# A change to a kernel

A Trainium2 kernel in Tile. Each change is traced through the code before it is run; then its result is given, and at the end why.

## The inputs

From the reference program:

~~~python
D_MODEL = 1024
BATCH = 1
SEQ = 1024
DEPTH = 1
CHUNK = 64
SGU_BLOCK = 128
SGU_WIDTH = D_MODEL
SGU_GROUPS = 8
SGU_GROUP_DIM = SGU_WIDTH // SGU_GROUPS
RWKV_HEAD = 64
RWKV_WIDTH = D_MODEL
RWKV_HEADS = RWKV_WIDTH // RWKV_HEAD
DECAY_LORA = max(32, int(round(1.8 * D_MODEL ** 0.5 / 32)) * 32)
ICLR_LORA = max(32, int(round(1.8 * D_MODEL ** 0.5 / 32)) * 32)
GATE_LORA = max(32, int(round(0.6 * D_MODEL ** 0.8 / 32)) * 32)
D_FF = int(round(8 * D_MODEL / 3 / 128)) * 128
CONV_WIDTH = 3
LN_EPS = 1e-5
GN_EPS = 64e-5
ALPHA = (2.0 * DEPTH) ** 0.25
BETA = (8.0 * DEPTH) ** -0.25
SHIFT_W = 3 * RWKV_WIDTH + DECAY_LORA + ICLR_LORA + GATE_LORA
IN_COLS = 2 * SGU_WIDTH + SHIFT_W + 2 * D_MODEL
IN_SPLITS = [SGU_WIDTH, 2 * SGU_WIDTH, 2 * SGU_WIDTH + SHIFT_W]
RWKV_SPLITS = [RWKV_WIDTH, 2 * RWKV_WIDTH, 3 * RWKV_WIDTH, 3 * RWKV_WIDTH + DECAY_LORA,
               3 * RWKV_WIDTH + DECAY_LORA + ICLR_LORA]
_first_inputs = setup_inputs
~~~

The reference program's inputs, by name, type and shape:

~~~text
x: float32 [1, 1024, 1024]
ln_in_g: float32 [1024]
ln_in_b: float32 [1024]
w_in: float32 [1, 1024, 7456]
b_gate: float32 [1, 2048]
mu_shift: float32 [1, 3360]
sgu_ln_g: float32 [1, 1024]
sgu_ln_b: float32 [1, 1024]
w_s: float32 [1, 8, 128, 128]
b_s: float32 [1, 8, 128]
w0: float32 [1, 1024]
w2: float32 [1, 64, 1024]
a0: float32 [1, 1024]
a2: float32 [1, 64, 1024]
g2: float32 [1, 160, 1024]
k_k: float32 [1, 1024]
k_a: float32 [1, 1024]
r_k: float32 [1, 16, 64]
lnx_g: float32 [1, 1024]
lnx_b: float32 [1, 1024]
w_o: float32 [1, 1024, 1024]
ln1_g: float32 [1, 1024]
ln1_b: float32 [1, 1024]
w_up: float32 [1, 1024, 5376]
conv_w: float32 [1, 3, 2688]
conv_b: float32 [1, 2688]
w_down: float32 [1, 2688, 1024]
ln2_g: float32 [1, 1024]
ln2_b: float32 [1, 1024]
~~~

## The kernel

This version passes the check below. Parts that the changes do not touch are left out, as marked.

~~~python
from contextlib import ExitStack
import numpy as np
import concourse.bass as bass
from concourse import mybir
from concourse._compat import with_exitstack
from concourse.masks import make_identity
F32 = mybir.dt.float32
F32R = mybir.dt.float32r
AF = mybir.ActivationFunctionType
ALU = mybir.AluOpType
AX = mybir.AxisListType
P = 128
D = 1024
S = 1024
HT = 512
KT = 8
NCH = 8
NPAIR = 8
FF = 2688
NF = FF // P
GRP = 3
ALPHA = 2.0 ** 0.25
LN_EPS = 1e-5
GN_EPS = 64e-5
DECAY_C = float(np.exp(-0.5))
C_W0, C_A0, C_KK, C_KA, C_RK, C_LG, C_LB = (8 * i for i in range(7))
C_BGA, C_BGB, C_MUR, C_MUK, C_MUV = (56 + 8 * i for i in range(5))
C_MUL = 96
C_LNG, C_LNB, C_L1G, C_L1B = 99, 107, 115, 123
C_SLG, C_SLB = 131, 139
C_CW = 147
C_CB = C_CW + 3 * NF
NPAR = C_CB + NF
T_U, T_V, T_R, T_K, T_VAL, T_L, T_GA, T_GB = 0, 8, 16, 24, 32, 40, 43, 51
@with_exitstack
def hybrid_block(ctx: ExitStack, tc, x, w_in, pars, rows, bs, ws, lor, w_o, w_up, w_dn, out):
    nc = tc.nc
    V, A, G, T = nc.vector, nc.scalar, nc.gpsimd, nc.tensor
    const = ctx.enter_context(tc.tile_pool(name="const", bufs=1))
    dram = ctx.enter_context(tc.tile_pool(name="dram", bufs=1, space=bass.MemoryType.DRAM))
    tiny = ctx.enter_context(tc.tile_pool(name="tiny", bufs=4))
    xl_d = dram.tile([KT, P, D], F32, name="xl_d")
    v_d = dram.tile([KT, P, KT, P], F32, name="v_d")
    m_d = dram.tile([KT, P, S], F32, name="m_d")
    a_d = [dram.tile([64, 1040], F32, name=f"a_d{i}") for i in range(2)]
    y_d = [dram.tile([64, 1040], F32, name=f"y_d{i}") for i in range(2)]
    x_d = [dram.tile([64, 1040], F32, name=f"x_d{i}") for i in range(2)]
    ident = const.tile([P, P], F32, name="ident")
    make_identity(nc, ident)
    par = const.tile([P, NPAR], F32, name="par")
    nc.sync.dma_start(par, pars)
    omu = const.tile([P, 27], F32, name="omu")
    V.tensor_scalar(omu, par[:, C_MUR:C_MUR + 27], -1.0, 1.0, ALU.mult, ALU.add)
    oka = const.tile([P, 8], F32, name="oka")
    V.tensor_scalar(oka, par[:, C_KA:C_KA + 8], -0.5, 1.0, ALU.mult, ALU.add)
    hpar = const.tile([P, 40], F32, name="hpar")
    for i, b in enumerate((C_W0, C_A0, C_KA, C_BGA, C_BGB)):
        V.tensor_scalar(hpar[:, 8 * i:8 * i + 8], par[:, b:b + 8], 0.5, None, ALU.mult)
    eps_ln = const.tile([P, 1], F32, name="eps_ln")
    G.memset(eps_ln, LN_EPS)
    eps_gn = const.tile([P, 1], F32, name="eps_gn")
    G.memset(eps_gn, GN_EPS)
    tri = const.tile([P, P], F32, name="tri")
# ... lines 64 to 66 left out
    bones = const.tile([P, P], F32R, name="bones")
    V.tensor_copy(bones, tri)
    cm = const.tile([P, P], F32, name="cm")
    V.scalar_tensor_tensor(cm, tri, -1.0 / 64.0, ident, ALU.mult, ALU.add)
    ones = const.tile([P, P], F32, name="ones")
# ... lines 72 to 74 left out
        rs = slice(64 * q, 64 * q + 64)
        G.affine_select(out=tri[rs, 0:64], in_=tri[rs, 0:64], pattern=[[1, 64]], compare_op=ALU.is_gt,
                        fill=0.0, base=0, channel_multiplier=-1)
        G.affine_select(out=tri[rs, 64:128], in_=tri[rs, 64:128], pattern=[[1, 64]], compare_op=ALU.is_ge,
                        fill=0.0, base=0, channel_multiplier=-1)
    bmsk = const.tile([P, 64], F32, name="bmsk")
    G.memset(bmsk, 1.0)
    for q in range(2):
        rs = slice(64 * q, 64 * q + 64)
        G.affine_select(out=bmsk[rs].rearrange("p (b i) -> p b i", i=16), in_=bmsk[rs].rearrange("p (b i) -> p b i", i=16),
                        pattern=[[-16, 4], [0, 16]], compare_op=ALU.is_ge, fill=0.0, base=-16, channel_multiplier=1)
    smask = const.tile([P, P], F32, name="smask")
    G.memset(smask, 1.0)
    G.memset(smask.rearrange("p (c t) -> p c t", t=64)[:, :, 0:1], 0.0)
    def rstd_of(var, eps, scale=1.0, n=1, tag="rs"):
        s = tiny.tile([P, n], F32, name="rs_s", tag=tag + "s")
        A.activation(s, var, AF.Sqrt, bias=eps, scale=scale)
        r = tiny.tile([P, n], F32, name="rs_r", tag=tag + "r")
        V.reciprocal(r, s)
        return r
    def normalize(dst, src):
        st = tiny.tile([P, 2, 6], F32, name="ln_st")
        for q in range(2):
            V.bn_stats(st[:, q, :], src[:, q * HT:(q + 1) * HT])
        mv = tiny.tile([P, 2], F32, name="ln_mv")
        V.bn_aggr(mv, st)
        r = rstd_of(mv[:, 1:2], eps_ln)
        V.tensor_scalar(dst, src, mv[:, 0:1], r, ALU.subtract, ALU.mult)
    def layer_norm(dst, src, g_bc, b_bc):
        normalize(dst, src)
        V.tensor_tensor(dst, dst, g_bc, ALU.mult)
        G.tensor_tensor(dst, dst, b_bc, ALU.add)
    def split(hi, lo, raw, hi_eng="a", lo_eng="g"):
        if hi_eng == "a":
            A.copy(hi, raw)
        else:
            V.tensor_copy(hi, raw)
        (G if lo_eng == "g" else V).tensor_tensor(lo, raw, hi.bitcast(F32), ALU.subtract)
    def mm3(ps, lh, ll, rh, rl, first, last):
        T.matmul(ps, lh, rh, start=first, stop=False)
        T.matmul(ps, lh, rl, start=False, stop=False)
        T.matmul(ps, ll, rh, start=False, stop=last)
    def pool(name, bufs, space=None, side=None):
        kw = {} if space is None else {"space": space}
        return tc.tile_pool(name=name, bufs=bufs, side=side, reuse_waits="tile", **kw)
    PSUM = bass.MemoryType.PSUM
    st_w, st_s, st_t, st_m, st_l = (ExitStack() for _ in range(5))
    tpool = st_t.enter_context(pool("tpool", 1, side="right"))
    xh = [tpool.tile([P, KT, HT], F32R, name=f"xh{h}") for h in range(2)]
    xlo = [tpool.tile([P, KT, HT], F32R, name=f"xlo{h}") for h in range(2)]
    wp = st_w.enter_context(pool("wp", 2))
    sp = st_s.enter_context(pool("sp", 2))
    ps_m = st_m.enter_context(pool("ps_m", 2, PSUM))
    def load_w(t):
        wr = wp.tile([P, D], F32, name="wr", bufs=1)
        nc.sync.dma_start(wr, w_in[t])
        wh = wp.tile([P, D], F32R, name="wh")
        wl = wp.tile([P, D], F32R, name="wl")
        split(wh, wl, wr)
        return wh, wl
    def gemm(w, h, m=P):
        ps = ps_m.tile([P, HT], F32, name="ps")
        for k in range(KT):
            mm3(ps[0:m, :], w[0][:, k * P:k * P + m], w[1][:, k * P:k * P + m],
                xh[h][:, k, :], xlo[h][:, k, :], k == 0, k == KT - 1)
        return ps
    def shifted(pl, dst, ps, prev, mu, om, m=P):
        sh = pl.tile([P, HT + 1], F32, name="sh")
        if prev is None:
            G.memset(sh[0:m, 0:1], 0.0)
        else:
            G.tensor_copy(sh[0:m, 0:1], prev[0:m, :])
        A.mul(sh[0:m, 1:HT + 1], ps[0:m, :], mu[0:m])
        V.scalar_tensor_tensor(dst, ps[0:m, :], om[0:m], sh[0:m, 0:HT], ALU.mult, ALU.add)
        if prev is not None:
            return None
        cr = tiny.tile([P, 1], F32, name="shc")
        G.tensor_copy(cr[0:m, :], sh[0:m, HT:HT + 1])
        return cr
    lo_p = st_l.enter_context(pool("lora", 1))
    wst_w = lo_p.tile([P, S], F32R, name="wst_w")
    wst_a = lo_p.tile([P, S], F32R, name="wst_a")
    gd0 = lo_p.tile([P, S], F32, name="gd0")
    gd1 = lo_p.tile([96, S], F32R, name="gd1")
    wl_, prevs = [], [None] * 3
    def lora(i, h, ps):
        m = (P, P, 32)[i]
        hs = slice(h * HT, (h + 1) * HT)
        sl = gd0[:, hs] if i == 1 else aw.tile([m, HT], F32, name="gd")
# ... lines 164 to 171 left out
        lo = aw.tile([m, HT], F32, name="gdl")
        for rs, dst in parts:
            V.tensor_copy(dst[rs, hs], sl[rs])
            V.tensor_tensor(lo[rs], sl[rs], dst[rs, hs].bitcast(F32), ALU.subtract)
        mv_ = aw.tile([P, HT], F32, name="gdm")
# ... lines 177 to 186 left out
    with ExitStack() as st:
        aw = st.enter_context(pool("aw", 3))
        ps_t = st.enter_context(pool("ps_ta", 4, PSUM))
        def ln_norm(n):
            xt = aw.tile([P, D], F32, name="xt", bufs=6)
            nc.sync.dma_start(xt, x[n * P:(n + 1) * P, :])
            st_ = tiny.tile([P, 2, 6], F32, name="ln_st")
            for q in range(2):
                V.bn_stats(st_[:, q, :], xt[:, q * HT:(q + 1) * HT])
            mv = tiny.tile([P, 2], F32, name="ln_mv")
            V.bn_aggr(mv, st_)
            r = rstd_of(mv[:, 1:2], eps_ln)
            V.scalar_tensor_tensor(mv[:, 0:1], mv[:, 0:1], -1.0, r, ALU.mult, ALU.mult)
            A.activation(xt, xt, AF.Identity, bias=mv[:, 0:1], scale=r)
            nc.sync.dma_start(xl_d[n], xt)
            return xt
        def ln_spread(n, xt):
            h, off = n // 4, (n % 4) * P
            for q in range(2):
                pt = ps_t.tile([P, 4, P], F32, name="pt")
                xf = aw.tile([P, 4, P], F32, name="xf")
                for k in range(4):
                    kk = 4 * q + k
                    T.transpose(pt[:, k, :], xt[:, kk * P:(kk + 1) * P], ident)
                for k in range(4):
                    gk = par[:, C_LNG + 4 * q + k:C_LNG + 4 * q + k + 1]
                    bk_ = par[:, C_LNB + 4 * q + k:C_LNB + 4 * q + k + 1]
                    if q:
                        A.activation(xf[:, k, :], pt[:, k, :], AF.Identity, bias=bk_, scale=gk)
                    else:
                        V.tensor_scalar(xf[:, k, :], pt[:, k, :], gk, bk_, ALU.mult, ALU.add)
                dh = xh[h][:, 4 * q:4 * q + 4, off:off + P]
                V.tensor_copy(dh, xf)
                (G if q else V).tensor_tensor(xlo[h][:, 4 * q:4 * q + 4, off:off + P], xf, dh.bitcast(F32), ALU.subtract)
        SK = 2
# ... lines 222 to 234 left out
        zrow = aw.tile([64, 1040], F32, name="zrow", bufs=1)
# ... lines 236 to 239 left out
    with ExitStack() as st:
        ep = st.enter_context
# ... lines 242 to 244 left out
        sm = ep(pool("sm", 2))
        ps_p = ep(pool("ps_p", 3, PSUM))
        ps_c = ep(pool("ps_c", 2, PSUM))
        ps_y = ep(pool("ps_y", 1, PSUM))
        def ftile(tag="f", dt=F32):
            return fp.tile([P, HT], dt, name=tag, tag=tag, bufs={"f": 5, "ff": 2}[tag])
        def stile():
            return sp.tile([P, HT], F32, name="fs")
        vst = sp.tile([P, HT], F32, name="fv")[:, 0:6 * KT * KT].rearrange("p (n c s) -> p n c s", n=KT, c=KT)
        vmv = const.tile([P, KT, 2], F32, name="vmv")
        vrs = const.tile([P, KT], F32, name="vrs")
        gen = {}
        HD = (slice(0, 64), slice(64, 128))
        def c8(t):
            return t.rearrange("p (c t) -> p c t", t=64)
        def stage_g(p, nm):
            base, mc = {"k": (T_K, 1), "r": (T_R, 0), "v": (T_VAL, 2)}[nm]
            w = load_w(base + p)
            prev = None
            for h in range(2):
                ps = gemm(w, h)
                dst = b2p.tile([P, HT], F32, name="t_" + nm)
                prev = shifted(b1, dst, ps, prev, par[:, C_MUR + 8 * mc + p:C_MUR + 8 * mc + p + 1],
                               omu[:, 8 * mc + p:8 * mc + p + 1])
                gen[nm, p, h] = dst
            if nm == "v":
                raw = b1.tile([P, 3, P], F32, name="lraw")
                nc.sync.dma_start(raw, lor[p][:, 0:3, :])
                g0w = b2p.tile([P, P], F32, name="g0w")
                nc.sync.dma_start(g0w, lor[p][:, 3, :])
                wah = b1.tile([P, 2, P], F32R, name="wah")
                wal = b1.tile([P, P], F32R, name="wal")
                g1w = b2p.tile([96, P], F32R, name="g1w")
                V.tensor_copy(wah, raw[:, 0:2, :])
                for i in range(2):
                    V.tensor_tensor(wal[HD[i]], raw[HD[i], i, :], wah[HD[i], i, :].bitcast(F32), ALU.subtract)
                V.tensor_copy(g1w, raw[0:96, 2, :])
                V.tensor_tensor(g1w[64:96], raw[64:96, 2, :], g1w[64:96].bitcast(F32), ALU.subtract)
                gen["lw", p] = wah, wal, g0w, g1w
        def head_sum(ps, t):
            th, tl = ftile(dt=F32R), ftile(dt=F32R)
            A.copy(th, t)
            G.tensor_tensor(tl, t, th.bitcast(F32), ALU.subtract)
            T.matmul(ps, bones, th, start=True, stop=False)
            T.matmul(ps, bones, tl, start=False, stop=True)
        def stage_a(p, h):
# ... lines 291 to 296 left out
            pk = ps_p.tile([P, HT], F32, name="pp")
# ... lines 298 to 303 left out
            psw = ps_p.tile([P, HT], F32, name="pp")
            psa = ps_p.tile([P, HT], F32, name="pp")
# ... lines 306 to 316 left out
            gam = b2p.tile([P, NCH, 65], F32, name="gam")
# ... lines 318 to 321 left out
            ar = [b2p.tile([P, NCH, 2, 64], F32, name=f"ar{hd}") for hd in range(2)]
            bk = b1.tile([P, NCH, 2, 64], F32, name="bk")
# ... lines 324 to 335 left out
            nb = b2p.tile([P, NCH, 2, 64], F32, name="nb")
            for hd in range(2):
                rs = HD[hd]
                ot = HD[1 - hd]
                for q in range(2):
                    pg = ps_p.tile([P, 4, 2, 64], F32, name="pp")
# ... lines 342 to 352 left out
            bkt = b2p.tile([P, NCH, P], F32, name="bkt")
            for q in range(2):
                pb = ps_p.tile([P, 4, P], F32, name="pp")
# ... lines 356 to 358 left out
            sv = [b2p.tile([P, NCH, 64], F32, name=f"sv{hd}") for hd in range(2)]
            pv = ps_p.tile([P, NCH, 64], F32, name="pp")
# ... lines 361 to 369 left out
            psb = ps_p.tile([P, HT], F32, name="pp")
            head_sum(psb, bo)
            bv = b2p.tile([P, HT], F32, name="bv")
            V.tensor_tensor(bv, psb, v, ALU.mult)
            gen["u", p, h] = (ar, bkt, sv, nb, gam, bv)
        def stage_b(p, h):
            nb = gen["u", p, h][3]
            i = h
            da = b1.tile([64, 16, 16], F32, name="da")
            nc.sync.dma_start(da, a_d[i][:, 0:1024].rearrange("u (s t) -> u s t", t=64)[:, :, 0:16])
            yd = b1.tile([64, 16, 16], F32, name="yd")
            E = V
            E.tensor_copy(yd, da)
            E.memset(yd.rearrange("u s t -> u (s t)")[:, 0:256:17], 1.0)
            for s in range(1, 15):
                n = 15 - s
                tm = b1.tile([64, 64], F32, name="tm", bufs=2)
# ... lines 387 to 390 left out
            xd = b1.tile([64, 16, 16], F32, name="xd")
            E.tensor_copy(xd, yd.rearrange("u s t -> u t s"))
            y1 = b1.tile([P, NCH, 64], F32, name="iy")
            x1 = b1.tile([P, NCH, 64], F32, name="ix")
# ... lines 395 to 399 left out
            def prod(lhs, rhs):
                pr = ps_p.tile([P, NCH, 64], F32, name="pp")
                for c in range(NCH):
                    for rs in HD:
                        T.matmul(pr[rs, c, :], lhs[rs, c], rhs[rs, c], start=True, stop=True)
                return pr
            rw = b1.tile([P, NCH, 64], F32, name="ir")
            V.tensor_tensor(rw, prod(nb[:, :, 0, :], x1), bmsk.unsqueeze(1).to_broadcast([P, NCH, 64]), ALU.mult)
            y = y1
            for k in range(3):
                yn = (b2p if k == 2 else b1).tile([P, NCH, 64], F32, name="y3" if k == 2 else "ix")
                V.tensor_tensor(yn, prod(rw, y), y1, ALU.add)
                y = yn
            y3 = y
            gen["y3", p, h] = y3
        carry = {}
        def stage_chain(p, h):
            ar, bkt, sv, nb, gam, bv = gen["u", p, h]
            y3 = gen["y3", p, h]
            for hd in range(2):
                rs = HD[hd]
                if h == 0:
                    G.memset(sv[hd][rs, 0, :], 0.0)
                else:
                    G.tensor_copy(sv[hd][rs, 0, :], carry[p][rs, :])
            py = ps_y.tile([P, NCH, 64], F32, name="py")
            for c in range(NCH):
                lastc = h == 1 and c == NCH - 1
                px = ps_c.tile([P, 64], F32, name="pc")
                for hd in range(2):
                    T.matmul(px[HD[hd], :], ar[hd][:, c, 0, :], sv[hd][:, c, :], start=True, stop=True)
                xs = sm.tile([P, 64], F32, name="xs")
                V.tensor_copy(xs, px)
                for hd in range(2):
                    T.matmul(py[HD[hd], c, :], ar[hd][:, c, 1, :], sv[hd][:, c, :], start=True, stop=False)
                if not lastc:
                    sgm = sm.tile([P, 64], F32, name="sgm")
                    for hd in range(2):
                        rs = HD[hd]
                        G.tensor_scalar(sgm[rs, :], sv[hd][rs, c, :], gam[rs, c, 64:65], None, ALU.mult)
                pu = ps_c.tile([P, 64], F32, name="pc")
                for rs in HD:
                    T.matmul(pu[rs, :], y3[rs, c, :], xs[rs, :], start=True, stop=True)
                V.tensor_copy(sv[0][HD[0], c, :], pu[HD[0], :])
                V.tensor_copy(sv[1][HD[1], c, :], pu[HD[1], :])
                if not lastc:
                    pst = ps_c.tile([P, 64], F32, name="pc")
                    for hd in range(2):
                        T.matmul(pst[HD[hd], :], bkt[:, c, HD[hd]], sv[hd][:, c, :], start=True, stop=True)
                    if c == NCH - 1:
                        cr = sm.tile([P, 64], F32, name="cr", bufs=1)
                        carry[p] = cr
                        V.scalar_tensor_tensor(cr, pst, gam[:, c, 64:65], sgm, ALU.mult, ALU.add)
                    else:
                        for hd in range(2):
                            rs = HD[hd]
                            V.scalar_tensor_tensor(sv[hd][rs, c + 1, :], pst[rs, :], gam[rs, c, 64:65], sgm[rs, :],
                                                   ALU.mult, ALU.add)
                for hd in range(2):
                    rs = HD[hd]
                    T.matmul(py[rs, c, :], nb[rs, c, 1, :], sv[hd][rs, c, :], start=False, stop=True)
            yq = ftile("ff")
            A.activation(yq, py.rearrange("p c t -> p (c t)"), AF.Square)
            ssq = tiny.tile([P, NCH], F32, name="ssq")
            V.tensor_reduce(ssq, c8(yq), AX.X, ALU.add)
            rg = rstd_of(ssq, eps_gn, scale=1.0 / 64.0, n=NCH, tag="gn")
            yn = ftile("ff")
            V.tensor_tensor(c8(yn), py, rg.unsqueeze(2).to_broadcast([P, NCH, 64]), ALU.mult)
            gen["yn", p, h] = c8(yn)
        def stage_fin(p, h):
            yn, (_, _, g0w, g1w), bv = gen["yn", p, h], gen["lw", p], gen["u", p, h][5]
            pc = lambda base: par[:, base + p:base + p + 1]
            hs = slice(h * HT, (h + 1) * HT)
            pt = ps_p.tile([P, HT], F32, name="pp")
            for c in range(NCH):
                for rs in HD:
                    T.matmul(pt[rs, c * 64:c * 64 + 64], yn[rs, c, :], ident[rs, rs], start=True, stop=True)
            yf = ftile("ff")
            A.activation(yf, pt, AF.Identity, bias=pc(C_LB), scale=pc(C_LG))
            G.tensor_tensor(yf, yf, bv, ALU.add)
            psg = ps_p.tile([P, HT], F32, name="pp")
            T.matmul(psg, g0w, gd0[:, hs], start=True, stop=False)
            T.matmul(psg, g1w, gd1[:, hs], start=False, stop=True)
            yb = sp.tile([P, HT], F32, name="yb")
            V.tensor_tensor(yb, yf, psg, ALU.mult)
            gen["yb", p, h] = yb
        def stage_v(c):
            w = load_w(T_V + c)
            ps = [gemm(w, h) for h in range(2)]
            for h in range(2):
                tg = stile()
                A.activation(tg, ps[h], AF.Gelu)
                pt = ps_m.tile([P, 4, P], F32, name="ps")
# ... lines 493 to 499 left out
        def stage_vstat():
            for n in range(KT):
                V.bn_aggr(vmv[:, n, :], vst[:, n, :, :])
            A.activation(vrs, vmv[:, :, 1], AF.Sqrt, bias=eps_ln)
            V.reciprocal(vrs, vrs)
        def stage_u(p):
            wu = load_w(T_U + p)
            wst = sp.tile([P, P], F32, name="wst", bufs=1)
            nc.scalar.dma_start(wst, ws[p])
            bsb = sp.tile([P, P], F32, name="bsb", bufs=1)
            nc.scalar.dma_start(bsb, bs[p:p + 1, :].partition_broadcast(P))
            gus = []
            for h in range(2):
                pu = gemm(wu, h)
                gu = sp.tile([P, HT], F32, name="gu")
                A.activation(gu, pu, AF.Gelu)
                gus.append(gu)
            vts = []
            for h in range(2):
                vt = sp.tile([P, HT], F32, name="fv").rearrange("p (n c) -> p n c", c=P)
                nc.scalar.dma_start(vt, v_d[p][:, 4 * h:4 * h + 4, :])
                for n in range(4):
                    m = 4 * h + n
                    V.tensor_scalar(vt[:, n, :], vt[:, n, :], vmv[:, m, 0:1], vrs[:, m:m + 1], ALU.subtract, ALU.mult)
                vts.append(vt)
            gen["sgu", p] = gus, vts, wst, bsb
        def stage_z(p):
            gus, vts, wst, bsb = gen["sgu", p]
            pw = ps_m.tile([P, P], F32, name="ps")
            T.transpose(pw, wst, ident)
            wsT = sp.tile([P, P], F32, name="wst", bufs=1)
            A.copy(wsT[0:64, :], pw[0:64, :])
            A.copy(wsT[64:128, 64:128], pw[64:128, 64:128])
            G.memset(wsT[64:128, 0:64], 0.0)
            pr = ps_m.tile([P, P], F32, name="ps")
            T.matmul(pr, ones, wsT, start=True, stop=True)
            V.scalar_tensor_tensor(bsb, pr, par[:, C_SLB + p:C_SLB + p + 1], bsb, ALU.mult, ALU.add)
            for h in range(2):
                pz = ps_m.tile([P, 4, P], F32, name="ps")
                for n in range(4):
                    T.matmul(pz[:, n, :], vts[h][:, n, :], wsT, start=True, stop=True)
                z = stile()
                V.scalar_tensor_tensor(z.rearrange("p (n c) -> p n c", c=P), pz, par[:, C_SLG + p:C_SLG + p + 1],
                                       bsb.unsqueeze(1).to_broadcast([P, 4, P]), ALU.mult, ALU.add)
                G.tensor_tensor(gus[h], gus[h], z, ALU.mult)
        def stage_ga(p):
            gus = gen["sgu", p][0]
            wg = load_w(T_GA + p)
            for h in range(2):
                pg = gemm(wg, h)
                ga = stile()
                A.activation(ga, pg, AF.Tanh, bias=hpar[:, 24 + p:25 + p], scale=0.5)
                V.scalar_tensor_tensor(gus[h], ga, 1.0, gus[h], ALU.add, ALU.mult)
        def stage_gb(p):
            gus = gen["sgu", p][0]
            wb = load_w(T_GB + p)
            for h in range(2):
                pb = gemm(wb, h)
                gb = stile()
                A.activation(gb, pb, AF.Tanh, bias=hpar[:, 32 + p:33 + p], scale=0.5)
                V.scalar_tensor_tensor(gb, gb, 1.0, gen["yb", p, h], ALU.add, ALU.mult)
                V.tensor_tensor(gus[h], gus[h], gb, ALU.add)
                if p + 1 < NPAIR:
                    nc.scalar.dma_start(m_d[p][:, h * HT:(h + 1) * HT], gus[h])
            return gus
        NU = 2 * NPAIR
        for nm in "krv":
# ... lines 567 to 574 left out
        for u in range(NU):
# ... lines 576 to 592 left out
            else:
                stage_gb(p - 1)
            stage_fin(p, h)
            if h == 1 and p + 2 < NPAIR:
                stage_g(p + 2, "k")
                stage_g(p + 2, "r")
        stage_u(NPAIR - 1)
        stage_z(NPAIR - 1)
        stage_ga(NPAIR - 1)
        gus = stage_gb(NPAIR - 1)
    st_l.close()
    st_t.close()
    xp = ctx.enter_context(pool("xp", 1, side="right"))
    x1h = [xp.tile([P, KT, HT], F32R, name=f"x1h{h}") for h in range(2)]
    x1l = [xp.tile([P, KT, HT], F32R, name=f"x1l{h}") for h in range(2)]
    acc = [xp.tile([P, D], F32, name=f"acc{n}") for n in range(KT)]
    with ExitStack() as st:
        wop = st.enter_context(pool("wop", 1))
        ps_o = st.enter_context(pool("ps_o", 3, PSUM))
        ps_t = st.enter_context(pool("ps_to", 3, PSUM))
        woh = [wop.tile([P, D], F32R, name=f"woh{k}") for k in range(KT)]
        wol = [wop.tile([P, D], F32R, name=f"wol{k}") for k in range(KT)]
        for k in range(KT):
            wr = wop.tile([P, D], F32, name="wor", bufs=2)
            nc.sync.dma_start(wr, w_o[k * P:(k + 1) * P, :])
            split(woh[k], wol[k], wr, lo_eng="v" if k % 2 else "g")
        bx = [wop.tile([P, D], F32, name=f"bx{i}") for i in range(2)]
        for i in range(2):
            nc.scalar.dma_start(bx[i], rows[i:i + 1, :].partition_broadcast(P))
            A.mul(bx[i], bx[i], ALPHA)
        C7 = (KT - 1) * P
        for n in range(KT):
            h, off = n // 4, (n % 4) * P
            mr = wp.tile([P, KT, P], F32, name="wr", bufs=1)
            nc.sync.dma_start(mr[:, 0:KT - 1, :], m_d[0:KT - 1, :, n * P:(n + 1) * P].rearrange("k p t -> p k t"))
            mh = wp.tile([P, D], F32R, name="wh")
            ml = wp.tile([P, D], F32R, name="wl")
            split(mh[:, 0:C7], ml[:, 0:C7], mr.rearrange("p k t -> p (k t)")[:, 0:C7], lo_eng="v")
            split(mh[:, C7:D], ml[:, C7:D], gus[h][:, off:off + P], hi_eng="v", lo_eng="v")
            nc.scalar.dma_start(acc[n], xl_d[n])
            G.tensor_tensor(acc[n], acc[n], bx[0], ALU.mult)
            G.tensor_tensor(acc[n], acc[n], bx[1], ALU.add)
            for j in range(2):
                js = slice(j * HT, (j + 1) * HT)
                po = ps_o.tile([P, HT], F32, name="po")
                for k in range(KT):
                    ks = slice(k * P, (k + 1) * P)
                    mm3(po, mh[:, ks], ml[:, ks], woh[k][:, js], wol[k][:, js], k == 0, k == KT - 1)
                V.scalar_tensor_tensor(acc[n][:, js], po, 0.5, acc[n][:, js], ALU.mult, ALU.add)
            normalize(acc[n], acc[n])
            for q in range(2):
                pt = ps_t.tile([P, 4, P], F32, name="pt2")
                xf = wop.tile([P, 4, P], F32, name="xf2", bufs=2)
                for k in range(4):
                    kk = 4 * q + k
                    T.transpose(pt[:, k, :], acc[n][:, kk * P:(kk + 1) * P], ident)
                for k in range(4):
                    kk = 4 * q + k
                    A.activation(xf[:, k, :], pt[:, k, :], AF.Identity, bias=par[:, C_L1B + kk:C_L1B + kk + 1],
                                 scale=par[:, C_L1G + kk:C_L1G + kk + 1])
                dh = x1h[h][:, 4 * q:4 * q + 4, off:off + P]
                V.tensor_copy(dh, xf)
                V.tensor_tensor(x1l[h][:, 4 * q:4 * q + 4, off:off + P], xf, dh.bitcast(F32), ALU.subtract)
    st_m.close()
    st_s.close()
    st_w.close()
    with ExitStack() as st:
        ep = st.enter_context
        fw = ep(pool("fw", 2))
        fs = ep(pool("fs", 2))
        hp = ep(pool("hp", GRP + 1))
        ps_u = ep(pool("ps_u", 4, PSUM))
        ps_d = ep(pool("ps_d", 4, PSUM))
        def load2(src, nm, bufs):
            wr = fw.tile([P, D], F32, name="wr2")
            nc.sync.dma_start(wr, src)
            wh = fw.tile([P, D], F32R, name=nm + "h", bufs=bufs)
            wl = fw.tile([P, D], F32R, name=nm + "l", bufs=bufs)
            split(wh, wl, wr)
            return wh, wl
        def up(w, h):
            ps = ps_u.tile([P, HT], F32, name="pu")
            for k in range(KT):
                mm3(ps, w[0][:, k * P:(k + 1) * P], w[1][:, k * P:(k + 1) * P],
                    x1h[h][:, k, :], x1l[h][:, k, :], k == 0, k == KT - 1)
            return ps
        bc = [fs.tile([P, D], F32, name=f"bf{i}", bufs=1) for i in range(4)]
        for g in range(NF // GRP):
            hh, hl, wd = [], [], []
            for f in range(g * GRP, (g + 1) * GRP):
                wg = load2(w_up[f], "fu", 3)
                wv = load2(w_up[NF + f], "fu", 3)
                wd.append(load2(w_dn[f * P:(f + 1) * P, :], "fd", GRP))
                th = hp.tile([P, S], F32R, name="th")
                tl = hp.tile([P, S], F32R, name="tl")
                gb = fs.tile([P, S + 2], F32, name="gb", bufs=1)
                G.memset(gb[:, 0:2], 0.0)
                cw = lambda i: par[:, C_CW + i * NF + f:C_CW + i * NF + f + 1]
                ts = []
                for h in range(2):
                    pg = up(wg, h)
                    A.copy(gb[:, 2 + h * HT:2 + (h + 1) * HT], pg)
                    t0 = fs.tile([P, HT], F32, name="t0", bufs=3)
                    A.activation(t0, pg, AF.Identity, bias=par[:, C_CB + f:C_CB + f + 1], scale=cw(2))
                    V.scalar_tensor_tensor(t0, gb[:, 1 + h * HT:1 + (h + 1) * HT], cw(1), t0, ALU.mult, ALU.add)
                    V.scalar_tensor_tensor(t0, gb[:, h * HT:(h + 1) * HT], cw(0), t0, ALU.mult, ALU.add)
                    A.activation(t0, t0, AF.Gelu)
                    ts.append(t0)
                for h in range(2):
                    hs = slice(h * HT, (h + 1) * HT)
                    pv = up(wv, h)
                    V.tensor_tensor(ts[h], ts[h], pv, ALU.mult)
                    V.tensor_copy(th[:, hs], ts[h])
                    G.tensor_tensor(tl[:, hs], ts[h], th[:, hs].bitcast(F32), ALU.subtract)
                hh.append(th)
                hl.append(tl)
            if g == 0:
                for i in range(4):
                    nc.scalar.dma_start(bc[i], rows[2 + i:3 + i, :].partition_broadcast(P))
                for i in range(2):
                    A.mul(bc[i], bc[i], ALPHA)
                for n in range(KT):
                    V.tensor_tensor(acc[n], acc[n], bc[0], ALU.mult)
                    (V if n % 2 else G).tensor_tensor(acc[n], acc[n], bc[1], ALU.add)
            for n in range(KT):
                ns = slice(n * P, (n + 1) * P)
                for j in range(2):
                    js = slice(j * HT, (j + 1) * HT)
                    po = ps_d.tile([P, HT], F32, name="pd")
                    for i in range(GRP):
                        mm3(po, hh[i][:, ns], hl[i][:, ns], wd[i][0][:, js], wd[i][1][:, js], i == 0, i == GRP - 1)
                    V.tensor_tensor(acc[n][:, js], acc[n][:, js], po, ALU.add)
                if g == NF // GRP - 1:
                    layer_norm(acc[n], acc[n], bc[2], bc[3])
                    nc.sync.dma_start(out[n * P:(n + 1) * P, :], acc[n])
def _col_tiles(w):
    k, c = w.shape
    n = (c + P - 1) // P
    if n * P != c:
        w = np.concatenate([w, np.zeros((k, n * P - c), w.dtype)], 1)
    return np.ascontiguousarray(w.reshape(k // P, P, n, P).transpose(2, 1, 0, 3).reshape(n, P, (k // P) * P))
def _cols(v):
    v = np.asarray(v).reshape(-1)
    n = (v.size + P - 1) // P
    v = np.concatenate([v, np.zeros(n * P - v.size, v.dtype)])
    return v.reshape(n, P).T
def _layout(inp):
    g = {k: np.asarray(v) for k, v in inp.items()}
    w_in = g["w_in"][0]
# ... lines 742 to 749 left out
    rows = [g["ln_in_g"], g["ln_in_b"], g["ln1_g"][0], g["ln1_b"][0],
            g["ln2_g"][0], g["ln2_b"][0]]
    c = np.ascontiguousarray
    w2, a2, g2 = g["w2"][0], g["a2"][0], g["g2"][0]
    lor = np.stack([np.tile(w2, (2, 1)), np.tile(a2, (2, 1)), np.tile(g2[P:160], (4, 1)), g2[0:P]])
# ... lines 755 to 763 left out
        _col_tiles(c(g["w_up"][0])),
        c(g["w_down"][0]),
    ]
def kernel(**inputs):
# ... lines 768 to 772 left out
    for i, a in enumerate(_layout(inputs)):
        arrays[f"in_{i}_dram"] = a
        args.append(nc.dram_tensor(f"in_{i}_dram", a.shape, mybir.dt.from_np(a.dtype), kind="ExternalInput").ap())
    args.append(nc.dram_tensor("out_0_dram", (S, D), F32, kind="ExternalOutput").ap())
# ... lines 777 to 781 left out
~~~

## The check

Each version is built for the chip and then run in the instruction-level simulator with its race detector on. The run must end, and the outputs must be finite and agree with the reference within bounds. A version can fail by a data race, a semaphore race, a deadlock, NaN or inf, wrong values, a read of memory that it has not written, or a refusal by the build. The simulator fills memory that was never written with NaN and refuses most reads of bytes that still belong to an earlier tile. Tile gives a tile its slot at its first write; tiles of one tag take their slots in the order in which the code first writes them, while other ready work may be reordered; a deadlock over slots is found when the kernel is built. The race detector takes semaphore waits and drains, with what follows from them, as order. Queue order serves between TensorE's matmuls and transposes, except in the row-tile case below; on another engine it does not order a compute instruction's write after an earlier compute instruction's read, whatever the distance. It also counts as data races, when nothing orders them, two engines on one PSUM bank and 32-partition quadrant, reads included; two matmuls from different row tiles of one tiling mode into one bank and quadrant; and two Pool instructions in which different Q7 cores both read or both write the same 16 partitions, the cores being counted from each operand's start partition. A wait on an engine's compute instruction covers its earlier compute instructions. Most reads of SBUF or PSUM bytes last written under another tensor's name are refused, padding included.

## Change 1, to the kernel above

~~~diff
--- before.py
+++ after.py
@@ -92,18 +92,20 @@
         r = tiny.tile([P, n], F32, name="rs_r", tag=tag + "r")
         V.reciprocal(r, s)
         return r
-    def normalize(dst, src):
+    def ln_stats(src):
         st = tiny.tile([P, 2, 6], F32, name="ln_st")
         for q in range(2):
             V.bn_stats(st[:, q, :], src[:, q * HT:(q + 1) * HT])
         mv = tiny.tile([P, 2], F32, name="ln_mv")
         V.bn_aggr(mv, st)
-        r = rstd_of(mv[:, 1:2], eps_ln)
+        return mv, rstd_of(mv[:, 1:2], eps_ln)
+    def ln_scale(src):
+        mv, r = ln_stats(src)
+        V.scalar_tensor_tensor(mv[:, 0:1], mv[:, 0:1], -1.0, r, ALU.mult, ALU.mult)
+        return r, mv[:, 0:1]
+    def normalize(dst, src):
+        mv, r = ln_stats(src)
         V.tensor_scalar(dst, src, mv[:, 0:1], r, ALU.subtract, ALU.mult)
-    def layer_norm(dst, src, g_bc, b_bc):
-        normalize(dst, src)
-        V.tensor_tensor(dst, dst, g_bc, ALU.mult)
-        G.tensor_tensor(dst, dst, b_bc, ALU.add)
     def split(hi, lo, raw, hi_eng="a", lo_eng="g"):
         if hi_eng == "a":
             A.copy(hi, raw)
@@ -125,18 +127,20 @@
     wp = st_w.enter_context(pool("wp", 2))
     sp = st_s.enter_context(pool("sp", 2))
     ps_m = st_m.enter_context(pool("ps_m", 2, PSUM))
-    def load_w(t):
+    def load_w(t, src=None):
         wr = wp.tile([P, D], F32, name="wr", bufs=1)
-        nc.sync.dma_start(wr, w_in[t])
+        nc.sync.dma_start(wr, w_in[t] if src is None else src)
         wh = wp.tile([P, D], F32R, name="wh")
         wl = wp.tile([P, D], F32R, name="wl")
         split(wh, wl, wr)
         return wh, wl
-    def gemm(w, h, m=P):
-        ps = ps_m.tile([P, HT], F32, name="ps")
+    def gemm(w, h, m=P, xs=None, ps=None):
+        if ps is None:
+            ps = ps_m.tile([P, HT], F32, name="ps")
+        th, tl = (xh, xlo) if xs is None else xs
         for k in range(KT):
             mm3(ps[0:m, :], w[0][:, k * P:k * P + m], w[1][:, k * P:k * P + m],
-                xh[h][:, k, :], xlo[h][:, k, :], k == 0, k == KT - 1)
+                th[h][:, k, :], tl[h][:, k, :], k == 0, k == KT - 1)
         return ps
     def shifted(pl, dst, ps, prev, mu, om, m=P):
         sh = pl.tile([P, HT + 1], F32, name="sh")
@@ -190,14 +194,8 @@
         def ln_norm(n):
             xt = aw.tile([P, D], F32, name="xt", bufs=6)
             nc.sync.dma_start(xt, x[n * P:(n + 1) * P, :])
-            st_ = tiny.tile([P, 2, 6], F32, name="ln_st")
-            for q in range(2):
-                V.bn_stats(st_[:, q, :], xt[:, q * HT:(q + 1) * HT])
-            mv = tiny.tile([P, 2], F32, name="ln_mv")
-            V.bn_aggr(mv, st_)
-            r = rstd_of(mv[:, 1:2], eps_ln)
-            V.scalar_tensor_tensor(mv[:, 0:1], mv[:, 0:1], -1.0, r, ALU.mult, ALU.mult)
-            A.activation(xt, xt, AF.Identity, bias=mv[:, 0:1], scale=r)
+            r, nm = ln_scale(xt)
+            A.activation(xt, xt, AF.Identity, bias=nm, scale=r)
             nc.sync.dma_start(xl_d[n], xt)
             return xt
         def ln_spread(n, xt):
@@ -422,21 +420,23 @@
                     G.memset(sv[hd][rs, 0, :], 0.0)
                 else:
                     G.tensor_copy(sv[hd][rs, 0, :], carry[p][rs, :])
-            py = ps_y.tile([P, NCH, 64], F32, name="py")
+            py = ps_y.tile([P, NCH // 2, P], F32, name="py")
             for c in range(NCH):
                 lastc = h == 1 and c == NCH - 1
                 px = ps_c.tile([P, 64], F32, name="pc")
                 for hd in range(2):
                     T.matmul(px[HD[hd], :], ar[hd][:, c, 0, :], sv[hd][:, c, :], start=True, stop=True)
                 xs = sm.tile([P, 64], F32, name="xs")
-                V.tensor_copy(xs, px)
+                A.copy(xs, px)
+                yo = py[HD[c % 2], c // 2, :]
                 for hd in range(2):
-                    T.matmul(py[HD[hd], c, :], ar[hd][:, c, 1, :], sv[hd][:, c, :], start=True, stop=False)
+                    T.matmul(yo[:, HD[hd]], ar[hd][:, c, 1, :], sv[hd][:, c, :],
+                             start=c < 2 and hd == 0, stop=False)
                 if not lastc:
                     sgm = sm.tile([P, 64], F32, name="sgm")
                     for hd in range(2):
                         rs = HD[hd]
-                        G.tensor_scalar(sgm[rs, :], sv[hd][rs, c, :], gam[rs, c, 64:65], None, ALU.mult)
+                        A.mul(sgm[rs, :], sv[hd][rs, c, :], gam[rs, c, 64:65])
                 pu = ps_c.tile([P, 64], F32, name="pc")
                 for rs in HD:
                     T.matmul(pu[rs, :], y3[rs, c, :], xs[rs, :], start=True, stop=True)
@@ -455,25 +455,28 @@
                             rs = HD[hd]
                             V.scalar_tensor_tensor(sv[hd][rs, c + 1, :], pst[rs, :], gam[rs, c, 64:65], sgm[rs, :],
                                                    ALU.mult, ALU.add)
-                for hd in range(2):
-                    rs = HD[hd]
-                    T.matmul(py[rs, c, :], nb[rs, c, 1, :], sv[hd][rs, c, :], start=False, stop=True)
+                if c % 2:
+                    for hd in range(2):
+                        rs = HD[hd]
+                        for q in range(2):
+                            T.matmul(py[HD[q], c // 2, rs], nb[rs, c - 1 + q, 1, :], sv[hd][rs, c - 1 + q, :],
+                                     start=False, stop=c == NCH - 1 and hd == 1)
             yq = ftile("ff")
-            A.activation(yq, py.rearrange("p c t -> p (c t)"), AF.Square)
+            yf = py.rearrange("p c n -> p (c n)")
+            A.activation(yq, yf, AF.Square)
             ssq = tiny.tile([P, NCH], F32, name="ssq")
             V.tensor_reduce(ssq, c8(yq), AX.X, ALU.add)
             rg = rstd_of(ssq, eps_gn, scale=1.0 / 64.0, n=NCH, tag="gn")
             yn = ftile("ff")
-            V.tensor_tensor(c8(yn), py, rg.unsqueeze(2).to_broadcast([P, NCH, 64]), ALU.mult)
-            gen["yn", p, h] = c8(yn)
+            V.tensor_tensor(c8(yn), c8(yf), rg.unsqueeze(2).to_broadcast([P, NCH, 64]), ALU.mult)
+            gen["yn", p, h] = yn
         def stage_fin(p, h):
             yn, (_, _, g0w, g1w), bv = gen["yn", p, h], gen["lw", p], gen["u", p, h][5]
             pc = lambda base: par[:, base + p:base + p + 1]
             hs = slice(h * HT, (h + 1) * HT)
             pt = ps_p.tile([P, HT], F32, name="pp")
-            for c in range(NCH):
-                for rs in HD:
-                    T.matmul(pt[rs, c * 64:c * 64 + 64], yn[rs, c, :], ident[rs, rs], start=True, stop=True)
+            for i in range(4):
+                T.transpose(pt[:, i * P:(i + 1) * P], yn[:, i * P:(i + 1) * P], ident)
             yf = ftile("ff")
             A.activation(yf, pt, AF.Identity, bias=pc(C_LB), scale=pc(C_LG))
             G.tensor_tensor(yf, yf, bv, ALU.add)
@@ -525,17 +528,17 @@
             gen["sgu", p] = gus, vts, wst, bsb
         def stage_z(p):
             gus, vts, wst, bsb = gen["sgu", p]
-            pw = ps_m.tile([P, P], F32, name="ps")
+            pw = ps_p.tile([P, P], F32, name="pp")
             T.transpose(pw, wst, ident)
             wsT = sp.tile([P, P], F32, name="wst", bufs=1)
             A.copy(wsT[0:64, :], pw[0:64, :])
             A.copy(wsT[64:128, 64:128], pw[64:128, 64:128])
             G.memset(wsT[64:128, 0:64], 0.0)
-            pr = ps_m.tile([P, P], F32, name="ps")
+            pr = ps_p.tile([P, P], F32, name="pp")
             T.matmul(pr, ones, wsT, start=True, stop=True)
             V.scalar_tensor_tensor(bsb, pr, par[:, C_SLB + p:C_SLB + p + 1], bsb, ALU.mult, ALU.add)
             for h in range(2):
-                pz = ps_m.tile([P, 4, P], F32, name="ps")
+                pz = ps_p.tile([P, 4, P], F32, name="pp")
                 for n in range(4):
                     T.matmul(pz[:, n, :], vts[h][:, n, :], wsT, start=True, stop=True)
                 z = stile()
@@ -598,28 +601,40 @@
                 stage_g(p + 2, "r")
         stage_u(NPAIR - 1)
         stage_z(NPAIR - 1)
-        stage_ga(NPAIR - 1)
-        gus = stage_gb(NPAIR - 1)
     st_l.close()
-    st_t.close()
-    xp = ctx.enter_context(pool("xp", 1, side="right"))
-    x1h = [xp.tile([P, KT, HT], F32R, name=f"x1h{h}") for h in range(2)]
-    x1l = [xp.tile([P, KT, HT], F32R, name=f"x1l{h}") for h in range(2)]
-    acc = [xp.tile([P, D], F32, name=f"acc{n}") for n in range(KT)]
     with ExitStack() as st:
         wop = st.enter_context(pool("wop", 1))
         ps_o = st.enter_context(pool("ps_o", 3, PSUM))
         ps_t = st.enter_context(pool("ps_to", 3, PSUM))
-        woh = [wop.tile([P, D], F32R, name=f"woh{k}") for k in range(KT)]
-        wol = [wop.tile([P, D], F32R, name=f"wol{k}") for k in range(KT)]
-        for k in range(KT):
-            wr = wop.tile([P, D], F32, name="wor", bufs=2)
-            nc.sync.dma_start(wr, w_o[k * P:(k + 1) * P, :])
-            split(woh[k], wol[k], wr, lo_eng="v" if k % 2 else "g")
-        bx = [wop.tile([P, D], F32, name=f"bx{i}") for i in range(2)]
+        woh, wol = [None] * KT, [None] * KT
+        for nm in "raw l0 l1 l2 l3 xf h7 h0 h1 h2 h3 h4 l4 l5 l6 h5 l7 h6".split():
+            if nm == "raw":
+                raws = [wop.tile([P, D], F32, name="wor", bufs=4) for _ in range(4)]
+            elif nm == "xf":
+                xfs = [wop.tile([P, 4, P], F32, name="xf2", bufs=2) for _ in range(2)]
+            else:
+                (woh if nm[0] == "h" else wol)[int(nm[1])] = wop.tile([P, D], F32R, name="wo" + nm)
+        def load_wo(ks):
+            for k in ks:
+                wr = raws[k] if k < 4 else wop.tile([P, D], F32, name="wor", bufs=4)
+                nc.sync.dma_start(wr, w_o[k * P:(k + 1) * P, :])
+                split(woh[k], wol[k], wr, hi_eng="v" if k % 2 else "a", lo_eng="v" if k % 2 else "g")
+        L = NPAIR - 1
+        load_wo((0, 1))
+        load_wo((2, 3))
+        stage_ga(L)
+        load_wo((4, 5))
+        gus = stage_gb(L)
+        load_wo((6, 7))
+        bx = [wop.tile([P, D], F32, name="wor", bufs=4) for i in range(2)]
         for i in range(2):
             nc.scalar.dma_start(bx[i], rows[i:i + 1, :].partition_broadcast(P))
             A.mul(bx[i], bx[i], ALPHA)
+        st_t.close()
+        xp = ctx.enter_context(pool("xp", 1, side="right"))
+        x1h = [xp.tile([P, KT, HT], F32R, name=f"x1h{h}") for h in range(2)]
+        x1l = [xp.tile([P, KT, HT], F32R, name=f"x1l{h}") for h in range(2)]
+        acc = [xp.tile([P, D], F32, name=f"acc{n}") for n in range(KT)]
         C7 = (KT - 1) * P
         for n in range(KT):
             h, off = n // 4, (n % 4) * P
@@ -640,9 +655,12 @@
                     mm3(po, mh[:, ks], ml[:, ks], woh[k][:, js], wol[k][:, js], k == 0, k == KT - 1)
                 V.scalar_tensor_tensor(acc[n][:, js], po, 0.5, acc[n][:, js], ALU.mult, ALU.add)
             normalize(acc[n], acc[n])
+            if n == KT - 1:
+                wg0, wv0 = load_w(0, w_up[0]), load_w(0, w_up[NF])
+                up0 = [gemm(wg0, 0, xs=(x1h, x1l))]
             for q in range(2):
                 pt = ps_t.tile([P, 4, P], F32, name="pt2")
-                xf = wop.tile([P, 4, P], F32, name="xf2", bufs=2)
+                xf = xfs[q] if n == 0 else wop.tile([P, 4, P], F32, name="xf2", bufs=2)
                 for k in range(4):
                     kk = 4 * q + k
                     T.transpose(pt[:, k, :], acc[n][:, kk * P:(kk + 1) * P], ident)
@@ -653,15 +671,15 @@
                 dh = x1h[h][:, 4 * q:4 * q + 4, off:off + P]
                 V.tensor_copy(dh, xf)
                 V.tensor_tensor(x1l[h][:, 4 * q:4 * q + 4, off:off + P], xf, dh.bitcast(F32), ALU.subtract)
-    st_m.close()
+            if n == KT - 1:
+                up0.append(gemm(wv0, 0, xs=(x1h, x1l)))
     st_s.close()
-    st_w.close()
     with ExitStack() as st:
         ep = st.enter_context
         fw = ep(pool("fw", 2))
         fs = ep(pool("fs", 2))
         hp = ep(pool("hp", GRP + 1))
-        ps_u = ep(pool("ps_u", 4, PSUM))
+        ps_u = ep(pool("ps_u", 2, PSUM))
         ps_d = ep(pool("ps_d", 4, PSUM))
         def load2(src, nm, bufs):
             wr = fw.tile([P, D], F32, name="wr2")
@@ -670,18 +688,32 @@
             wl = fw.tile([P, D], F32R, name=nm + "l", bufs=bufs)
             split(wh, wl, wr)
             return wh, wl
-        def up(w, h):
-            ps = ps_u.tile([P, HT], F32, name="pu")
-            for k in range(KT):
-                mm3(ps, w[0][:, k * P:(k + 1) * P], w[1][:, k * P:(k + 1) * P],
-                    x1h[h][:, k, :], x1l[h][:, k, :], k == 0, k == KT - 1)
-            return ps
-        bc = [fs.tile([P, D], F32, name=f"bf{i}", bufs=1) for i in range(4)]
+        def up(w, h, own=False):
+            return gemm(w, h, xs=(x1h, x1l), ps=ps_u.tile([P, HT], F32, name="pu") if own else None)
+        def load_bc(i0):
+            bc = [fs.tile([P, D], F32, name=f"bf{i}", bufs=1) for i in range(2)]
+            for i in range(2):
+                nc.scalar.dma_start(bc[i], rows[i0 + i:i0 + i + 1, :].partition_broadcast(P))
+            return bc
+        def finish(n, bc):
+            mv, r = ln_stats(acc[n])
+            nm = tiny.tile([P, 1], F32, name="ln_nm", tag="rss")
+            V.scalar_tensor_tensor(nm, mv[:, 0:1], -1.0, r, ALU.mult, ALU.mult)
+            cut = HT if n < KT - 1 else 704
+            for j, js in enumerate((slice(0, cut), slice(cut, D))):
+                aj = acc[n][:, js]
+                if j or n < KT - 1:
+                    A.activation(aj, aj, AF.Identity, bias=nm, scale=r)
+                else:
+                    V.tensor_scalar(aj, aj, mv[:, 0:1], r, ALU.subtract, ALU.mult)
+                (G if j else V).tensor_tensor(aj, aj, bc[0][:, js], ALU.mult)
+                (V if n == KT - 1 and not j else G).tensor_tensor(aj, aj, bc[1][:, js], ALU.add)
+                nc.sync.dma_start(out[n * P:(n + 1) * P, js], aj)
         for g in range(NF // GRP):
             hh, hl, wd = [], [], []
             for f in range(g * GRP, (g + 1) * GRP):
-                wg = load2(w_up[f], "fu", 3)
-                wv = load2(w_up[NF + f], "fu", 3)
+                wg = load2(w_up[f], "fu", 2) if f else wg0
+                wv = load_w(0, w_up[NF + f]) if f else wv0
                 wd.append(load2(w_dn[f * P:(f + 1) * P, :], "fd", GRP))
                 th = hp.tile([P, S], F32R, name="th")
                 tl = hp.tile([P, S], F32R, name="tl")
@@ -690,7 +722,7 @@
                 cw = lambda i: par[:, C_CW + i * NF + f:C_CW + i * NF + f + 1]
                 ts = []
                 for h in range(2):
-                    pg = up(wg, h)
+                    pg = up(wg, h, True) if f or h else up0[0]
                     A.copy(gb[:, 2 + h * HT:2 + (h + 1) * HT], pg)
                     t0 = fs.tile([P, HT], F32, name="t0", bufs=3)
                     A.activation(t0, pg, AF.Identity, bias=par[:, C_CB + f:C_CB + f + 1], scale=cw(2))
@@ -700,20 +732,21 @@
                     ts.append(t0)
                 for h in range(2):
                     hs = slice(h * HT, (h + 1) * HT)
-                    pv = up(wv, h)
+                    pv = up(wv, h) if f or h else up0[1]
                     V.tensor_tensor(ts[h], ts[h], pv, ALU.mult)
                     V.tensor_copy(th[:, hs], ts[h])
                     G.tensor_tensor(tl[:, hs], ts[h], th[:, hs].bitcast(F32), ALU.subtract)
                 hh.append(th)
                 hl.append(tl)
             if g == 0:
-                for i in range(4):
-                    nc.scalar.dma_start(bc[i], rows[2 + i:3 + i, :].partition_broadcast(P))
+                bc = load_bc(2)
                 for i in range(2):
                     A.mul(bc[i], bc[i], ALPHA)
                 for n in range(KT):
                     V.tensor_tensor(acc[n], acc[n], bc[0], ALU.mult)
                     (V if n % 2 else G).tensor_tensor(acc[n], acc[n], bc[1], ALU.add)
+            if g == NF // GRP - 1:
+                bc = load_bc(4)
             for n in range(KT):
                 ns = slice(n * P, (n + 1) * P)
                 for j in range(2):
@@ -723,8 +756,9 @@
                         mm3(po, hh[i][:, ns], hl[i][:, ns], wd[i][0][:, js], wd[i][1][:, js], i == 0, i == GRP - 1)
                     V.tensor_tensor(acc[n][:, js], acc[n][:, js], po, ALU.add)
                 if g == NF // GRP - 1:
-                    layer_norm(acc[n], acc[n], bc[2], bc[3])
-                    nc.sync.dma_start(out[n * P:(n + 1) * P, :], acc[n])
+                    finish(n, bc)
+    st_m.close()
+    st_w.close()
 def _col_tiles(w):
     k, c = w.shape
     n = (c + P - 1) // P
~~~

### Trace

1. The hunks, in order.
- `ln_stats`, `ln_scale`, `normalize` refactored; `layer_norm` removed; tags ln_st, ln_mv, rss, rsr.
- `load_w` gains `src`; `gemm` gains `xs`, `ps`.
- `ln_norm` calls `ln_scale`.
- `stage_chain`: `py` becomes [128,4,128], one bank. Partitions are chunk parity, columns are head. `start=c < 2 and hd == 0`. `xs` and `sgm` move to ScalarE.
- The `nb` matmuls run in pairs at odd c; `stage_fin` uses four transposes.
- `stage_z`: PSUM tiles move from ps_m to ps_p, tag pp.
- Output phase: `wop` opens before `tpool` closes; tag wor has 4 bufs and also holds `bx`; `xp` opens later.
- n=7: `wg0`, `wv0` in wp, `up0` in ps_m; `xfs`.
- FFN: ps_m and wp stay open, ps_u is 2, fu is 2 bufs, bf0/bf1 are reloaded, `finish` puts `nm` in tag rss.

2. Refactor. `ln_scale` returns `r` and −mean·r, which are the operands the old `ln_norm` gave to the activation. The values do not change.

3. Written-bits of `py`. Does each sum start clean? The Trainium skill, PSUM — Partial Sum Buffer, states that a starting matmul clears the bits of the whole bank on the quadrants it writes, and that other matmuls overwrite where the bit is clear.
- c=0, hd=0: start, quadrants 0-1 cleared, columns 0-63 written. hd=1: columns 64-127 overwritten.
- c=1, hd=0: start on partitions 64-127, quadrants 0-1 untouched. The four `nb` matmuls then add on columns 0-127 of both halves.
- c=4: columns 256-383, bits clear, overwritten; added to at c=5.
- c=7: columns 384-511; all 128×512 words are written.
The deferred read `sv[hd][rs, c - 1 + q, :]` still holds the `pu` copy, since later trips write only indices c and c+1. The sums are the intended ones.

4. Row tiles into `py`. The line is `T.matmul(py[HD[q], c // 2, rs], nb[rs, c - 1 + q, 1, :], sv[hd][rs, c - 1 + q, :], start=False, ...)`. The Trainium skill, TensorE: Matmul & The Clock Gate, states that the row tile follows the operands' start partition and the column tile follows the output's. All four matmuls have K=64, M=64, one tiling mode. At c=1:
- hd0 q0: row 0, partitions 0-63, columns 0-63
- hd0 q1: row 0, partitions 64-127, columns 0-63
- hd1 q0: row 64, partitions 0-63, columns 64-127
- hd1 q1: row 64, partitions 64-127, columns 64-127
Before the change, `py[rs, c, :]` kept row 0 on quadrants 0-1 and row 64 on quadrants 2-3. Now both row tiles write all four quadrants of the one bank.
Does a wait lie between hd0 q1 and hd1 q1? hd0 q1 needs `V.tensor_copy(sv[0][HD[0], c, :], pu[HD[0], :])`. hd1 q1 needs `V.tensor_copy(sv[1][HD[1], c, :], pu[HD[1], :])`. Those copies wait on the `pu` matmuls, which precede hd0 q1, so that wait covers nothing later. No printed line puts another engine's access to `py` between the two; `A.activation(yq, yf, AF.Square)` follows the loop. Only queue order remains, and the check excludes it across row tiles. The PSUM page adds that software must synchronise different row tiles on one bank, and that disjoint columns still collide. The same pattern recurs at c=3, 5 and 7. This is a data race, first at p=0, h=0, c=1.

5. Norm and transpose. `c8(yf)` group index is 2·i+hd, 8 groups, which matches `ssq` [128,8] and `rg`. The transpose gives `pt[hd·64+v, i·128 + parity·64 + t]`, the old layout. The operands are fp32 SBUF with a PSUM output, and `yn` is fully written by the `tensor_tensor` line.

6. Engine moves. `A.copy(xs, px)` reads PSUM, which ScalarE may do; `px` has no other reader. `A.mul(sgm[rs, :], sv[hd][rs, c, :], gam[rs, c, 64:65])` takes a pointer scalar on the same partitions. VectorE's overwrite of `sv[..., c, :]` is a write after read on a tracked tile, as it was with GpSimd.

7. PSUM banks. Main phase 2+3+2+1 = 8. Output phase ps_m 2 + 3 + 3 = 8. FFN ps_m 2 + ps_u 2 + ps_d 4 = 8. `pw`, `pr`, `pz` each have their reader directly after, so three pp slots turn over. The call order of the stages and stage_a are partly left out.

8. Slots: can any tag lock?
- wor, 4 slots: raws 0-3, then k=4..7 each follow a finished `split`; `bx` take the slots of k=4,5. The name list holds h0-h7 and l0-l7, and `load_wo` writes all eight k before the first `mm3`.
- wh/wl, 2 slots: `wg0` follows `mh` of n=6, `wv0` follows `mh` of n=7, whose matmuls come before `normalize`. `wv` of f=1 waits for `up(wg, 1, True)` of f=0; f=2 waits for `wv0`'s last gemm. All are earlier in the code.
- ps, 2 slots: `up0[0]` and `up0[1]` hold both. f=0, h=1 gate uses ps_u (`own=True`). `up(wv, 1)` needs the slot of `up0[0]`, which is freed by the h=0 copy and activation.
- `up0` reads `x1h[0]`, `x1l[0]`, complete after n=3.
- bf0/bf1: last read at g=0, reloaded from rows 4, 5 (ln2) at g=6.
- rss, 4 slots: two tiles per `finish`.
No cycle forms.

9. SBUF. Output-phase peak: wp 20 KiB, sp 17, wop 64+16+4 = 84, xp 96, together 222,208 B. const is about 4,736 B and tiny 1,152 B with 32-byte padding, giving 228,096 B against 229,376 B. This exceeds the 208 KiB figure. The passing `wop` was 64+8+8+4 = 84 KiB with the same neighbours, so the real limit admits this sum. With `tpool` (64) in place of `xp` the sum is smaller. FFN: wp 20, xp 96, fw 48, fs about 18, hp 32 = 214 KiB, below 217. The pool order stays nested: sp closes before wp, and `xp` replaces `tpool` on the right.

10. `finish`. For n=0..6, columns 0-511 and 512-1023 each get scale `r` and bias `nm`. For n=7, columns 0-703 use `mv` and `r` on VectorE; `mv` is unmodified because `nm` is a separate tile. Columns 704-1023 use ScalarE. Gain, bias and the store cover every column, and the GpSimd operands all start at partition 0.

11. Weighing. Steps 7 to 9 give no refusal or deadlock at build from the printed lines, although space has at most about 1.3 KB of margin. Steps 3, 5 and 10 give correct values. In step 4 no data dependency forces a wait between the two matmuls, and the pair is met in the first `stage_chain`. The forecast is a data race on the `py` bank between row tile 0 and row tile 64.

Verdict before the run: it fails with a data race (chance of passing: 12 in 100).

### Result

The version failed with a data race.

~~~text
PsumBankConflict: PSUM bank conflict (core 0): PE WRITE(py_1803) and the earlier PE WRITE(py_1803) both use PSUM bank 7, partitions 64-95, and nothing orders them: the earlier instruction is PE instruction #886 and engine PE is only synchronized with PE instructions through #874. PSUM collision: two Tensor Engine matmuls from different row tiles (stationary operands at SBUF partitions 0 and 64, tiling mode 64x64) write the same PSUM bank quadrant (partitions 64-127 and 64-127) without ordering. The PE array runs different row tiles of one tiling mode concurrently; on trn2 this is NRT error 1004 (PSUM_COLLISION) at 4 or more fp32 columns per matmul and silently wrong sums at 1-2 columns.
Prior Instruction I-1845 :  PE Matmult out=[dt.float32@py_1803_set+32768:[[512, 64], [1, 64]]] in=[dt.float32@sv0_1036_set+64:[[512, 64], [1, 64]], dt.float32@nb_992_set+192:[[1024, 64], [1, 64]]] start_tensor_calc=False stop_tensor_calc=False tile_size=(64, 64) tile_position=(0, 64)  update:S[PE_49]+=3
Current Instruction I-1847 :  PE Matmult out=[dt.float32@py_1803_set+32832:[[512, 64], [1, 64]]] in=[dt.float32@sv1_1037_set+32832:[[512, 64], [1, 64]], dt.float32@nb_992_set+65728:[[1024, 64], [1, 64]]] start_tensor_calc=False stop_tensor_calc=False tile_size=(64, 64) tile_position=(64, 64) 
~~~

## Trying a fix

Step 4 of the trace found this fault. `py_1803` is `py`; I-1845 is the `nb` matmul hd0 q1 and I-1847 is hd1 q1, both on partitions 64-127 of bank 7. PE had waited only through #874, not for #886.

~~~diff
--- before.py
+++ after.py
@@ -243,5 +243,5 @@
         sm = ep(pool("sm", 2))
         ps_p = ep(pool("ps_p", 3, PSUM))
-        ps_c = ep(pool("ps_c", 2, PSUM))
+        ps_c = ep(pool("ps_c", 1, PSUM))
         ps_y = ep(pool("ps_y", 1, PSUM))
         def ftile(tag="f", dt=F32):
@@ -421,5 +421,5 @@
                 else:
                     G.tensor_copy(sv[hd][rs, 0, :], carry[p][rs, :])
-            py = ps_y.tile([P, NCH // 2, P], F32, name="py")
+            py = [ps_y.tile([P, NCH // 2, 64], F32, name=f"py{hd}") for hd in range(2)]
             for c in range(NCH):
                 lastc = h == 1 and c == NCH - 1
@@ -429,8 +429,7 @@
                 xs = sm.tile([P, 64], F32, name="xs")
                 A.copy(xs, px)
-                yo = py[HD[c % 2], c // 2, :]
                 for hd in range(2):
-                    T.matmul(yo[:, HD[hd]], ar[hd][:, c, 1, :], sv[hd][:, c, :],
-                             start=c < 2 and hd == 0, stop=False)
+                    T.matmul(py[hd][HD[c % 2], c // 2, :], ar[hd][:, c, 1, :], sv[hd][:, c, :],
+                             start=c < 2, stop=False)
                 if not lastc:
                     sgm = sm.tile([P, 64], F32, name="sgm")
@@ -460,14 +459,16 @@
                         rs = HD[hd]
                         for q in range(2):
-                            T.matmul(py[HD[q], c // 2, rs], nb[rs, c - 1 + q, 1, :], sv[hd][rs, c - 1 + q, :],
-                                     start=False, stop=c == NCH - 1 and hd == 1)
+                            T.matmul(py[hd][HD[q], c // 2, :], nb[rs, c - 1 + q, 1, :], sv[hd][rs, c - 1 + q, :],
+                                     start=False, stop=c == NCH - 1)
             yq = ftile("ff")
-            yf = py.rearrange("p c n -> p (c n)")
-            A.activation(yq, yf, AF.Square)
+            for hd in range(2):
+                A.activation(c8(yq)[:, hd:NCH:2, :], py[hd], AF.Square)
             ssq = tiny.tile([P, NCH], F32, name="ssq")
             V.tensor_reduce(ssq, c8(yq), AX.X, ALU.add)
             rg = rstd_of(ssq, eps_gn, scale=1.0 / 64.0, n=NCH, tag="gn")
             yn = ftile("ff")
-            V.tensor_tensor(c8(yn), c8(yf), rg.unsqueeze(2).to_broadcast([P, NCH, 64]), ALU.mult)
+            for hd in range(2):
+                V.tensor_tensor(c8(yn)[:, hd:NCH:2, :], py[hd],
+                                rg[:, hd:NCH:2].unsqueeze(2).to_broadcast([P, NCH // 2, 64]), ALU.mult)
             gen["yn", p, h] = yn
         def stage_fin(p, h):
~~~

Each head's row tile now writes its own bank, so no wait is needed between them. The main phase keeps 2 + 3 + 1 + 2 = 8 banks, and SBUF does not grow. One `pc` slot suffices because `px`, `pu` and `pst` are each read before the next is written. Groups 2i+hd keep the old layout for `ssq` and the transposes. Risks are the stepped slices and a later fault in the output phase, whose space margin is small. Chance of passing: 77 in 100.

The patched version passed the check.

The pass confirms that one bank per head removes the conflict, and shows no second fault; the patched version was not run on a chip. The patch cures the fault without a wait between the two row tiles. It gives up the second `pc` slot, the single bank for `py`, and the single square and scaling instructions over both heads. That nothing left out needs a second `ps_c` slot was a guess, which the pass bears out.

## Why change 1 failed

The Trainium skill, PSUM — Partial Sum Buffer, gives the rule: matmuls of different row tiles of one tiling mode on one bank and quadrant need synchronisation from software. The check does not take queue order as that synchronisation. Before the change, `py[rs, c, :]` tied the output half to the row tile, so the two row tiles never met in a quadrant.

A chip would be harmed too: that page reports error 1004 at four or more fp32 columns, and these matmuls write 64.

The trace in hindsight. The forecast of the trace was right, and step 4 decided it. One sentence of step 8 is false as written: `stage_ga(L)` and `stage_gb(L)` reach `mm3` through `gemm` before the last `load_wo`, so all eight k are written only before the first `mm3` that reads `woh`. Its conclusion stands.

The "p=0, h=0" of step 4 rested on the left-out call order; the message confirms only c=1. Step 7's bank count and step 9's space sum assumed that the left-out lines add nothing, and step 9 inferred the limit from the passing kernel.

The failing version was built and reached the simulator, which settles the space and slot doubts of steps 7 to 9 for it. The patched version keeps the four transposes and `finish` and passed, which supports steps 5 and 10 in the simulator. It supports step 3 only in part, since each head now has its own bank and its own starting matmuls.

To carry over. When a change re-lays a PSUM accumulator so that the output partitions no longer follow the operands' start partition, list row tile and quadrants for each matmul. Two row tiles of one tiling mode on one bank and quadrant need a semaphore wait or a drain between them, even on disjoint columns; otherwise give each row tile its own bank or its own quadrants.
